# A change to a kernel

A Trainium2 kernel in raw Bass. Each change is traced through the code before it is run; then its result is given, and at the end why.

## The inputs

From the reference program:

~~~python
D_MODEL = 1024
BATCH = 1
SEQ = 256
DEPTH = 2
D_CONV_A = 512
CONV_A_WIDTH = 3
D_CONV_B = 512
CONV_B_WIDTH = 31
N_HEADS = 16
HEAD_DIM = 64
D_ATTN = N_HEADS * HEAD_DIM
BLOCK_Q = 128
N_GROUPS = 4
EXPERTS_PER_GROUP = 8
N_EXPERTS = N_GROUPS * EXPERTS_PER_GROUP
TOP_K = 2
D_EXPERT = 512
ROW_CHUNK = 256
LN_EPS = 1e-5
DEEPNORM_ALPHA = (2 * DEPTH) ** 0.25
DEEPNORM_BETA = (8 * DEPTH) ** -0.25
N_EVEN = (DEPTH + 1) // 2
N_ODD = DEPTH // 2
D_IN_EVEN = 3 * D_CONV_A + 2 * D_CONV_B
D_MIX_EVEN = D_CONV_A + D_CONV_B
RMS_EPS = 1e-6
ROPE_THETA = 500000.0
SSD_HEAD_DIM = 64
SSD_D_INNER = D_MODEL
SSD_HEADS = SSD_D_INNER // SSD_HEAD_DIM
SSD_GROUPS = 4
SSD_D_STATE = 128
SSD_CONV = 4
SSD_CHUNK = 256
SSD_CONV_DIM = SSD_D_INNER + 2 * SSD_GROUPS * SSD_D_STATE
DIL_PAIRS = ((128, 1), (512, 4), (2048, 16))
DIL_HEAD_DIM = 64
DIL_HEADS_PER_GROUP = 8
DIL_HEADS = DIL_HEADS_PER_GROUP * len(DIL_PAIRS)
DIL_QKV = DIL_HEADS * DIL_HEAD_DIM
MOBA_HEAD_DIM = 64
def setup_inputs(seed=0):
    out = dict(first_inputs(seed))
    for name, value in second_inputs(seed + 1).items():
        if name != "x":
            out[name + "_2"] = value
    return out
def setup_inputs(seed=0):
    import zlib
    import numpy as np
    out = dict(_drawn_inputs(seed))
    spreads = {}
    factors = {'even_conv_b_bias': 3.97,
     'even_norm_b_b': 7.411,
     'router_group_b': 8.0,
     'router_expert_b': 6.291,
     'even_conv_b_2': 6.188,
     'even_q_norm_2': 8.0,
     'even_k_norm_2': 8.0,
     'odd_norm_w_2': 5.751,
     'odd_q_norm_2': 8.0,
     'odd_k_norm_2': 8.0}
    for name, (base, spread) in spreads.items():
        noise = np.random.default_rng([zlib.crc32(name.encode()), seed]).standard_normal(out[name].shape)
        drawn = base * np.exp(spread * noise) if base else spread * noise
        out[name] = jnp.asarray(drawn.astype(out[name].dtype))
    for name, factor in factors.items():
        out[name] = (out[name] * factor).astype(out[name].dtype)
    return out
~~~

## The kernel

This version passes the check below. Parts that the changes do not touch are left out, as marked.

~~~python
from contextlib import ExitStack
import numpy as np
import concourse.bass as bass
from concourse import mybir
F32 = mybir.dt.float32
I32 = mybir.dt.int32
ALU = mybir.AluOpType
ACT = mybir.ActivationFunctionType
AX = mybir.AxisListType.X
P = 128
TOK = 256
D = 1024
KT = D // P
ALPHA = 4 ** 0.25
# ... lines 15 to 24 stand in the diff
HEAD_COLS = 384
# ... lines 26 to 32 stand in the diff
TURN = {name: n for n, name in enumerate(TURNS)}
def layout(items):
    at, out = 0, {}
    for name, n in items:
# ... lines 37 to 39 left out
CONST, CONST_WORDS = layout([
    ("ident", P), ("alpha", P), ("upto", P), ("ones", P), ("before", P), ("from_on", P),
    ("mean", P), ("iota", SLOTS), ("rev8", 8), ("rev4", 4), ("stick_mul", HEAD_COLS),
    ("stick_add", HEAD_COLS), ("ssd_add", HEAD_COLS), ("att_add", 4 * HEAD_COLS),
    ("cos", 16), ("sin", 16)])
PARAM, PARAM_WORDS = layout([
    ("conv_a", 4 * CONV_A), ("conv_b", 4 * CONV_B), ("conv_bb", 4), ("norm_g", 4), ("norm_b", 4),
    ("router_w", 2 * KT * 36), ("router_b", 72), ("dt_w", KT * 16), ("conv2_w", 64),
    ("conv2_b", 16), ("norm4", 8), ("norm5", 8), ("ssd_norm", 8), ("dt_b", 16), ("a_log", 16),
    ("d_skip", 16), ("qk4", 128), ("qk5", 128)])
def constants():
# ... lines 51 to 57 left out
    put("ident", row == col)
# ... lines 59 to 64 left out
    put("iota", np.broadcast_to(np.arange(SLOTS), (P, SLOTS)))
    put("rev8", np.broadcast_to(8 - np.arange(8), (P, 8)))
    put("rev4", np.broadcast_to(4 - np.arange(4), (P, 4)))
# ... lines 68 to 88 left out
def build(nc, a, out, first=0, last=5):
# ... lines 90 to 98 left out
    with ctx:
# ... lines 100 to 102 left out
        def sem(name):
            if name not in sems:
                sems[name] = ctx.enter_context(nc.semaphore(name))
            return sems[name]
# ... lines 107 to 110 left out
        xT_w = sb("xT", KT * TOK)
        ln_w = sb("ln_rows", 2 * D)
        arena = sb("arena", ARENA)
        ps = ctx.enter_context(nc.psum_tensor("ps", [P, 8, 512], F32))
        def bank(b):
            return ps[:, b, :]
        def C(name):
            return con[:, CONST[name][0]:CONST[name][1]]
        def Q(name):
            return par[:, PARAM[name][0]:PARAM[name][1]]
        class Region:
            def __init__(self, at=0, whole=None, size=ARENA):
                self.at, self.whole, self.size = at, arena if whole is None else whole, size
            def __call__(self, words, pattern=None, **dims):
# ... lines 125 to 127 left out
                return v.rearrange(pattern, **dims) if pattern else v
        ident, ones = C("ident"), C("ones")
        x = x_w[:, :].rearrange("p (t c) -> p t c", t=2)
        xT = xT_w[:, :].rearrange("p (k t) -> p k t", k=KT)
        lnr = ln_w[:, :].rearrange("p (r c) -> p r c", r=2)
        slot8 = [ring[:, s * SLOT_WORDS:(s + 1) * SLOT_WORDS].rearrange("p (k n) -> p k n", k=8)
                 for s in range(RING)]
        slot4 = [ring[:, s * SLOT_WORDS:(s + 1) * SLOT_WORDS].rearrange("p (k n) -> p k n", k=4)
                 for s in range(RING)]
        sm = Region(whole=sb("small", 640), size=640)
        stats = sm(24, "p (t n s) -> p t n s", t=2, n=2)
        mv = sm(4, "p (t s) -> p t s", t=2)
        rstd = sm(2, "p (t s) -> p t s", t=2)
        lg = sm(72, "p (t n) -> p t n", t=2)
        gm = sm(2, "p (t n) -> p t n", t=2)
        ge = sm(8, "p (t n) -> p t n", t=2)
        gate = sm(2, "p (t n) -> p t n", t=2)
        g1h = sm(8, "p (t n) -> p t n", t=2)
        tie4 = sm(8, "p (t n) -> p t n", t=2)
        picked = sm(64, "p (t g j) -> p t g j", t=2, g=4)
        el = sm(16, "p (t n) -> p t n", t=2)
        tie8 = sm(16, "p (t n) -> p t n", t=2)
        top = sm(4, "p (n t o) -> p n t o", n=2, t=2)
        one_hot = sm(32, "p (n t j) -> p n t j", n=2, t=2)
        dexp = sm(2, "p (t n) -> p t n", t=2)
        w12 = sm(4, "p (n t o) -> p n t o", n=2, t=2)
        s8 = sm(16, "p (t n) -> p t n", t=2)
# ... lines 155 to 161 stand in the diff
        cnt_i = sb("cnt_i", 1, I32)
        root_w = sb("root_w", 3 * TOK)
        x_in = sem("x_in")
        const_in = sem("const_in")
        ln_in = sem("ln_in")
        w_in = [sem(f"w_in{s}") for s in range(RING)]
        chunk_done = sem("chunk_done")
# ... lines 169 to 172 left out
        def arrive(eng, g):
            eng.wait_ge(w_in[g % RING], 16 * (g // RING + 1))
        def wait_x(eng, stage):
            if stage == first:
                eng.wait_ge(x_in, 16)
            else:
                eng.wait_ge(x_ready, stage - first)
        class Steps:
            def __init__(self, eng, name):
                self.eng, self.sem, self.n = eng, sem(name), 0
# ... lines 183 to 185 left out
            def settle(self):
                if self.n:
                    self.eng.wait_ge(self.sem, self.n)
            def settle_but(self, n):
                self.eng.wait_ge(self.sem, self.n - n)
# ... lines 191 to 194 left out
        cv_mixT = r(KT * TOK, "p (k t) -> p k t", k=KT)
# ... lines 196 to 198 left out
        cv_sq = r(4 * TOK, "p (m t) -> p m t", m=4)
        cv_a = r(3 * 4 * TOK, "p (c m t) -> p c m t", c=3, m=4)
        cv_apad = r(4 * (TOK + CONV_A - 1), "p (m t) -> p m t", m=4)
# ... lines 202 to 213 stand in the diff
        sk_qk = r(2 * KT * TOK, "p (k t) -> p k t", k=2 * KT)
        sk_v = r(2 * D, "p (t c) -> p t c", t=2)
        sk_az = r(2 * HEAD_COLS, "p (b c) -> p b c", b=2)
# ... lines 217 to 243 left out
        at_qkT = r(KT * TOK, "p (k t) -> p k t", k=KT)
# ... lines 245 to 253 left out
        def stat(n0, n, **dims):
            return at_stat[:, n0:n0 + n].rearrange(
                "p (g t h) -> p g t h" if "g" in dims else "p (t h) -> p t h", **dims)
# ... lines 257 to 271 left out
        up_v = a["expert_w_up"].rearrange("l e (k p) n -> l e p k n", p=P)
        down_v = a["expert_w_down"].rearrange("l e (k p) n -> l e p k n", p=P)
# ... lines 274 to 294 left out
        def _(sp):
            sp.dma_start(x, a["x"][0].rearrange("(t p) c -> p t c", p=P)).then_inc(x_in, 16)
            def load(g, wide, src):
                if g >= RING:
# ... lines 299 to 334 stand in the diff
                else:
                    for n, (wide, src) in enumerate(streamed(stage)):
                        load(base[stage] + n, wide, src)
            sp.wait_ge(x_ready, len(on))
            sp.dma_start(out_v, x).then_inc(sem("out_stored"), 16)
            sp.wait_ge(sem("out_stored"), 16)
        @block.gpsimd
        def _(pool):
            pool.wait_ge(const_in, 32)
            for n, stage in enumerate(on):
                if stage <= MOE1:
# ... lines 346 to 348 left out
                    for k, v in enumerate((a[f"ln_{kind}_g"], a[f"ln_{kind}_b"])):
                        pool.dma_start(lnr[:, k, :], v[stage // 2:stage // 2 + 1, :]
                                       .broadcast_to([P, D])).then_inc(ln_in, 16)
                if stage == STICK:
                    for h in range(SB_HEADS):
# ... lines 354 to 356 left out
                        pool.tensor_tensor(sk_spm[:, h % 2, :], sk_sp[:, h % 2, :],
                                           C("stick_mul"), ALU.mult).then_inc(sem("sk_spm"), 1)
        @block.tensor
        def _(pe):
            def transposes(name, src):
                for b in range(4):
                    t, kk = b // 2, b % 2
                    for j in range(4):
                        k = 4 * kk + j
                        ins = pe.transpose(bank(b)[:, j * P:(j + 1) * P],
                                           src[:, t, k * P:(k + 1) * P], ident)
# ... lines 368 to 370 left out
            def channels(g, b0):
                arrive(pe, g)
                w = slot8[g % RING]
                for m in range(4):
                    o = ps[:, b0 + m // 2, (m % 2) * TOK:(m % 2 + 1) * TOK]
                    for k in range(KT):
                        ins = pe.matmul(o, w[:, k, m * P:(m + 1) * P], xT[:, k, :],
                                        start=(k == 0), stop=(k == KT - 1))
                ins.then_inc(chunk_done, 1)
            def tokens(g, b0):
# ... lines 381 to 386 left out
                ins.then_inc(chunk_done, 1)
# ... lines 388 to 392 left out
            def output(g0, n_chunks, mixT, scale):
                residual(scale)
                for c in range(n_chunks):
                    arrive(pe, g0 + c)
                    w = slot4[(g0 + c) % RING]
                    for t in range(2):
                        for n in range(2):
                            for k in range(4):
                                ins = pe.matmul(
                                    bank(2 * t + n), mixT[:, 4 * c + k, t * P:(t + 1) * P],
                                    w[:, k, n * 512:(n + 1) * 512], start=False,
                                    stop=(c == n_chunks - 1 and k == 3), skip_group_check=True)
                    ins.then_inc(chunk_done, 1)
            def conv_mixers():
# ... lines 407 to 419 left out
                for m in range(4):
                    ins = pe.matmul(ps[:, 0, 0:TOK], C("mean"), cv_g[:, m, :],
# ... lines 422 to 424 left out
                for m in range(4):
                    ins = pe.matmul(ps[:, 1, 0:TOK], C("mean"), cv_sq[:, m, :],
# ... lines 427 to 430 left out
                output(g + 5, 2, cv_mixT, C("alpha"))
            def moe_round(tag, rnd, first_g, chunk, arrived):
                def s(name):
                    return sem(f"{tag}_{name}")
                def gather(half):
                    for k in range(4):
                        for t in range(2):
                            kk = 4 * half + k
                            ins = pe.matmul(ps[:, 6 + half, k * P:(k + 1) * P],
                                            x[:, t, kk * P:(kk + 1) * P],
# ... lines 441 to 486 stand in the diff
                                            yg[:, n * 512:(n + 1) * 512], start=False,
                                            stop=False, skip_group_check=True)
                    ins.then_inc(s("scattered"), 1)
            def experts(stage, layer):
# ... lines 491 to 493 left out
                rw = Q("router_w").rearrange("p (l k n) -> p l k n", l=2, k=KT)
                for t in range(2):
                    for k in range(KT):
                        ins = pe.matmul(ps[:, 4, t * 36:(t + 1) * 36], xT[:, k, t * P:(t + 1) * P],
                                        rw[:, layer, k, :], start=(k == 0), stop=(k == KT - 1))
                ins.then_inc(sem("logits"), 1)
                residual(C("alpha"))
                pe.wait_ge(sem("chosen"), layer_no(stage))
                pe.matmul(ps[:, 5, 0:32], C("before"), s32[:, 0, :], start=True, stop=True)
                pe.matmul(ps[:, 5, 32:64], ones, s32[:, 0, :], start=True, stop=False)
                pe.matmul(ps[:, 5, 32:64], C("before"), s32[:, 1, :], start=False, stop=True)
                pe.matmul(ps[:, 5, 64:96], ones, s32[:, 0, :], start=True, stop=False)
                pe.matmul(ps[:, 5, 64:96], ones, s32[:, 1, :], start=False, stop=True)\
                    .then_inc(sem("ranked"), 1)
                b0 = base[stage]
                def arrived(eng, i, j):
                    g = b0 + j
                    eng.wait_ge(w_in[g % RING], i * 16 + 16 * (g // RING + 1))
                moe_round(f"m{layer}", 0, b0, chunk_done, arrived)
# ... lines 513 to 524 stand in the diff
                transposes("x2", x)
                wait_T("x2")
                for c in range(4):
                    if c >= 2:
# ... lines 529 to 534 left out
                def z(h):
# ... lines 536 to 539 left out
                    k = sk_qk[p0:p0 + 64, KT + h // 2, :]
# ... lines 541 to 543 left out
                def later(h):
                    pe.wait_ge(sem("sk_spm"), h + 1)
                    b, m = 2 + h % 2, sk_spm[:, h % 2, :]
                    pe.matmul(ps[:, b, 0:TOK], C("from_on"), m[:, 0:TOK], start=True, stop=False,
                              skip_group_check=True)
                    pe.matmul(ps[:, b, P:TOK], ones, m[:, TOK:HEAD_COLS], start=False, stop=True,
                              skip_group_check=True)
                    pe.matmul(ps[:, b, TOK:HEAD_COLS], C("from_on"), m[:, TOK:HEAD_COLS],
                              start=True, stop=True).then_inc(sem("sk_later"), 1)
                def mix(h):
# ... lines 554 to 557 left out
                    pe.matmul(ps[p0:p0 + 64, b, 0:TOK], sk_v[:, 0, h * 64:(h + 1) * 64],
                              w[:, 0:TOK], start=True, stop=False, skip_group_check=True)
                    pe.matmul(ps[p0:p0 + 64, b, P:TOK], sk_v[:, 1, h * 64:(h + 1) * 64],
                              w[:, TOK:HEAD_COLS], start=False, stop=True,
                              skip_group_check=True).then_inc(sem("sk_o"), 1)
# ... lines 563 to 569 left out
                pe.wait_ge(sem("sk_oT"), KT)
# ... lines 571 to 626 left out
            def ssd_dilated():
# ... lines 628 to 669 left out
                def run_sum(h):
# ... lines 671 to 673 left out
                    pe.matmul(o, av[:, 0, h:h + 1].broadcast_to([P, P]),
                              con[:, CONST["upto"][0]:CONST["ones"][1]], start=True, stop=False,
                              skip_group_check=True)
                    pe.matmul(ps[:, 4 + h % 2, P:TOK], av[:, 1, h:h + 1].broadcast_to([P, P]),
                              C("upto"), start=False, stop=True,
                              skip_group_check=True).then_inc(sem("ss_sum"), 1)
# ... lines 680 to 707 left out
            def block_attention():
# ... lines 709 to 726 left out
                output(g + 8, 2, mixT12, ident)
# ... lines 728 to 733 left out
        def _(act):
            step = Steps(act, "act_step")
            roots = [0]
            def move_T(name, dst, scale=1.0):
                for b in (0, 2):
                    act.wait_ge(transposed, 4 * turn[name] + b + 1)
                    act.activation(dst[:, 0:4, (b // 2) * P:(b // 2 + 1) * P],
                                   bank(b).rearrange("p (k c) -> p k c", k=4), ACT.Copy,
                                   scale=scale).then_inc(moved_T, 1)
            def done(g):
                act.wait_ge(chunk_done, g + 1)
# ... lines 745 to 752 left out
            def conv_mixers():
# ... lines 754 to 758 left out
                for c in range(3):
                    done(g + 2 + c)
                    act.activation(cv_a[:, c].rearrange("p (b m) t -> p b (m t)", b=2),
                                   two_banks(4 + 2 * (c % 2)), ACT.Copy)\
# ... lines 763 to 765 left out
                for m in range(4):
                    act.activation(cv_mixT[:, 4 + m, :], cv_g[:, m, :], ACT.Silu,
                                   bias=Q("norm_b")[:, m:m + 1], scale=Q("norm_g")[:, m:m + 1])\
                        .then_inc(sem("cv_mixed"), 1)
                root(2)
# ... lines 771 to 792 stand in the diff
                act.activation(ge, ge_m, ACT.Exp).then_inc(sem("g_exp"), 1)
                act.wait_ge(sem("gap"), layer_no(stage))
                act.activation(dexp[:, :, 0], gap, ACT.Exp).then_inc(sem("d_exp"), 1)
                moe_round(f"m{layer}", 0, chunk_done, base[stage])
# ... lines 797 to 805 stand in the diff
                move_T("x2", xT)
                for c in range(4):
                    done(g + c)
                    act.activation(sk_qk[:, 4 * c:4 * c + 4].rearrange("p (b m) t -> p b (m t)", b=2),
                                   two_banks(4 + 2 * (c % 2)), ACT.Copy,
                                   scale=0.125 if c < 2 else 1.0).then_inc(sem("sk_qk"), 1)
                for c in range(2):
                    done(g + 4 + c)
                    act.activation(sk_v[:, :, c * 512:(c + 1) * 512], two_banks(4 + 2 * c),
                                   ACT.Copy).then_inc(sem("sk_v"), 1)
# ... lines 816 to 831 left out
                def move_o(pr):
                    act.wait_ge(sem("sk_o"), 2 * pr + 2)
                    act.activation(sk_mixT[:, pr, :], ps[:, 4 + pr % 2, 0:TOK], ACT.Copy)\
# ... lines 835 to 843 left out
            def attention(grp, g, lse):
                def squares(n, b):
                    act.wait_ge(chunk_done, n + 1)
# ... lines 847 to 851 left out
                act.wait_ge(chunk_done, g + 2)
                act.activation(at_v, two_banks(2), ACT.Copy).then_inc(sem("at_v"), 1)
# ... lines 854 to 888 left out
            def ssd_dilated():
# ... lines 890 to 897 left out
                for c in range(4):
                    done(g + c)
                    for m in range(4):
                        src = ps[:, 4 + 2 * (c % 2) + m // 2, (m % 2) * TOK:(m % 2 + 1) * TOK]
# ... lines 902 to 908 left out
                for m in range(16):
                    act.wait_ge(sem("ss_conv"), m + 1)
                    act.activation(xa[:, m, :], xa[:, m, :], ACT.Silu).then_inc(sem("ss_silu"), 1)
                for c in range(2):
                    done(g + 4 + c)
                    act.activation(ss_z[:, :, c * 512:(c + 1) * 512], two_banks(4 + 2 * c),
                                   ACT.Silu).then_inc(sem("ss_z"), 1)
# ... lines 916 to 938 left out
            def block_attention():
# ... lines 940 to 943 left out
                for c in range(2):
                    done(g + 6 + c)
                    act.activation(at_g5[:, :, c * 512:(c + 1) * 512], two_banks(4 - 2 * c),
                                   ACT.Silu).then_inc(sem("at_g"), 1)
# ... lines 948 to 955 left out
        def _(dve):
# ... lines 957 to 973 left out
            def inv_root(o, i, scale, eps):
                n = int(np.prod(o.shape[1:]))
                dims = {2: "p (a) -> p a", 3: "p (a b) -> p a b"}[len(o.shape)]
# ... lines 977 to 1004 left out
            def taps(src, dst, w, n, bias=None):
                for k in range(n):
                    for m in range(4):
# ... lines 1008 to 1016 left out
                        else:
                            ins = dve.tensor_scalar(dst[:, m, :], src[:, m, 0:TOK],
                                                    w[:, m * n:m * n + 1], None, mul)
                        step.add(ins)
            def conv_mixers():
# ... lines 1022 to 1025 left out
                dve.wait_ge(chunk_done, g + 2)
# ... lines 1027 to 1035 left out
                dve.sem_inc(sem("cv_convolved"), 1)
# ... lines 1037 to 1043 left out
                step.run(dve.tensor_tensor(
                    cv_g, cv_g, ps[:, 0:1, 0:TOK].broadcast_to([P, 4, TOK]), sub))
# ... lines 1046 to 1048 left out
                dve.tensor_tensor(cv_g, cv_g, cv_rstd.unsqueeze(1).broadcast_to([P, 4, TOK]), mul)\
                    .then_inc(sem("cv_normed"), 1)
                dve.wait_ge(chunk_done, g + 7)
                layer_norm(CONV)
            def first_max(values, n, rev, vmax, one):
                tie = (tie4 if n == 4 else tie8)
                rv = rev.unsqueeze(1).broadcast_to([P, 2, n])
                step.run(dve.tensor_reduce(vmax, values, AX, ALU.max))
                step.run(dve.tensor_tensor(tie, values, vmax.unsqueeze(2).broadcast_to([P, 2, n]),
                                           eq))
                step.run(dve.tensor_tensor(tie, tie, rv, mul))
                step.run(dve.tensor_reduce(gidx, tie, AX, ALU.max))
                step.run(dve.tensor_tensor(one, rv, gidx.unsqueeze(2).broadcast_to([P, 2, n]), eq))
# ... lines 1062 to 1095 stand in the diff
                dve.wait_ge(sem("logits"), no)
                rb = Q("router_b")[:, 36 * layer:36 * layer + 36]
                step.run(dve.tensor_tensor(lg, ps[:, 4, 0:72].rearrange("p (t n) -> p t n", t=2),
                                           rb.unsqueeze(1).broadcast_to([P, 2, 36]), add))
                gmax = gm[:, :, 0]
                first_max(lg[:, :, 0:4], 4, C("rev4"), gmax, g1h)
                dve.tensor_tensor(ge_m, lg[:, :, 0:4], gm.broadcast_to([P, 2, 4]), sub)\
                    .then_inc(sem("shifted"), 1)
                step.run(dve.tensor_tensor(
                    picked, lg[:, :, 4:36].rearrange("p t (g j) -> p t g j", g=4),
                    g1h.unsqueeze(3).broadcast_to([P, 2, 4, 8]), mul))
                step.run(dve.tensor_reduce(el, picked.rearrange("p t g j -> p t j g"), AX, add))
                first_max(el, 8, C("rev8"), top[:, 0, :, 0], one_hot[:, 0])
                step.run(dve.scalar_tensor_tensor(el, one_hot[:, 0], -3e38, el, mul, add))
                first_max(el, 8, C("rev8"), top[:, 1, :, 0], one_hot[:, 1])
# ... lines 1111 to 1113 left out
                four = [P, 2, 4, 8]
                def spread(o, i):
                    return dve.tensor_tensor(o.rearrange("p t (g j) -> p t g j", g=4),
                                             g1h.unsqueeze(3).broadcast_to(four),
                                             i.unsqueeze(2).broadcast_to(four), mul)
# ... lines 1119 to 1127 left out
                step.run(dve.tensor_tensor(w8, one_hot[:, 0], w12[:, 0].broadcast_to([P, 2, 8]),
                                           mul))
                step.run(dve.tensor_tensor(tie8, one_hot[:, 1], w12[:, 1].broadcast_to([P, 2, 8]),
                                           mul))
                step.run(dve.tensor_tensor(w8, w8, tie8, add))
                step.run(spread(wt32, w8))
                step.run(dve.memset(rankm, -1.0))
                dve.wait_ge(sem("ranked"), no)
                step.run(dve.scalar_tensor_tensor(
                    rankm[:, :, 0:32], ps[:, 5, 0:64].rearrange("p (t n) -> p t n", t=2), 1.0,
                    s32, add, mul))
                step.run(dve.tensor_scalar(rankm[:, :, 0:32], rankm[:, :, 0:32], -1.0, None, add))
                step.run(dve.tensor_reduce(cnt_f, ps[:, 5, 64:96], AX, ALU.max))
                dve.tensor_copy(cnt_i[:, :], cnt_f).then_inc(sem(f"m{layer}_counted"), 1)
                moe_round(f"m{layer}", 0, chunk_done, base[stage])
# ... lines 1143 to 1157 stand in the diff
                move_T("x2", xT)
                def soft(h):
                    dve.wait_ge(sem("sk_l"), h + 1)
# ... lines 1161 to 1165 left out
                def logs(h):
# ... lines 1167 to 1172 left out
                    dve.scalar_tensor_tensor(sk_arg[:, h % 2, :], sk_d[:, h % 2, :], 0.0,
                                             C("stick_add"), ALU.min, add)\
# ... lines 1175 to 1180 left out
                dve.wait_ge(chunk_done, g + 8)
                layer_norm(STICK)
            def rms_norm(no):
                dve.wait_ge(sem("h_sq"), 2 * no)
                inv_root(rstd[:, :, 0], mv[:, :, 0], 1.0 / D, RMS_EPS)
                dve.tensor_tensor(at_h, x, rstd.broadcast_to([P, 2, D]), mul)\
                    .then_inc(sem("h_ready"), 1)
            def attention(grp, out_g, gains, mask, lse):
# ... lines 1189 to 1193 left out
                for w, b in ((0, 4), (1, 6)):
                    v = at_qk[:, :, 512 * w:512 * w + 512].rearrange("p t (h d) -> p t h d", d=64)
                    step.run(dve.tensor_tensor(
                        v, two_banks(b).rearrange("p t (h d) -> p t h d", d=64),
                        at_ss[:, :, 8 * w:8 * w + 8].unsqueeze(3).broadcast_to(heads), mul))
                    gain = gains[:, 64 * w:64 * w + 64].unsqueeze(1).unsqueeze(1)
                    step.run(dve.tensor_tensor(v, v, gain.broadcast_to(heads), mul))
# ... lines 1201 to 1210 left out
                dve.sem_inc(sem("at_qk"), 1)
# ... lines 1212 to 1250 left out
            def ssd_dilated():
# ... lines 1252 to 1284 left out
                for u in range(4):
                    dve.wait_ge(sem("ss_turned"), u + 1)
                    dve.tensor_copy(ss_x[:, u // 2, (u % 2) * 512:(u % 2 + 1) * 512],
                                    bank(2 + u % 2)).then_inc(sem("ss_x"), 1)
# ... lines 1289 to 1300 left out
                dve.sem_inc(sem("ss_xdt"), 1)
# ... lines 1302 to 1366 left out
            def finish(chunks):
                dve.wait_ge(chunk_done, chunks)
                dve.tensor_copy(x.rearrange("p t (n c) -> p (t n) c", n=2), ps[:, 0:4, :])\
                    .then_inc(x_ready, 1)
            def block_attention():
# ... lines 1372 to 1384 left out
                dve.sem_inc(sem("at_gated"), 1)
# ... lines 1386 to 1445 left out
~~~

## The check

Each version is built for the chip and then run in the instruction-level simulator with its race detector on. The run must end, and the outputs must be finite and agree with the reference within bounds. A version can fail by a data race, a semaphore race, a deadlock, NaN or inf, wrong values, a read of memory that it has not written, or a refusal by the build. The simulator fills memory that was never written with NaN and refuses most reads of bytes that still belong to an earlier tile.

## Change 1, to the kernel above

~~~diff
--- before.py
+++ after.py
@@ -15,10 +15,12 @@
 LN_EPS, RMS_EPS = 1e-5, 1e-6
 NEG = -1e30
 EXPERTS, GROUPS, PER_GROUP = 32, 4, 8
-PAIRS = EXPERTS // 2
-SLOTS = 64
+QUAD = 4
+QUADS = EXPERTS // QUAD
+SLOTS = P // QUAD
 ROUNDS = TOK // SLOTS
 FFN = 512
+QUAD_CHUNKS = 3 * QUAD
 SB_HEADS = 16
 SSD_HEADS = 16
 CONV_A, CONV_B = 3, 31
@@ -26,7 +28,7 @@
 RING = 6
 SLOT_WORDS = 4096
 ARENA = 15800
-STAGE_CHUNKS = [7, 6 * PAIRS, 8, 6 * PAIRS, 19, 10]
+STAGE_CHUNKS = [7, QUAD_CHUNKS * QUADS, 8, QUAD_CHUNKS * QUADS, 19, 10]
 BASE = [sum(STAGE_CHUNKS[:n]) for n in range(len(STAGE_CHUNKS))]
 CONV, MOE0, STICK, MOE1, SSD, MOBA = range(6)
 TURNS = ["x0", "x1", "x2", "x3", "h4", "y4", "qk0", "qk1", "qk2", "h5", "qk3", "qk4"]
@@ -155,7 +157,7 @@
         w8 = sm(16, "p (t n) -> p t n", t=2)
         s32 = sm(64, "p (t n) -> p t n", t=2)
         wt32 = sm(64, "p (t n) -> p t n", t=2)
-        rankm = sm(68, "p (t n) -> p t n", t=2)
+        rankm = sm(72, "p (t n) -> p t n", t=2)
         cnt_f = sm(1)
         ge_m = sm(8, "p (t n) -> p t n", t=2)
         gap, gidx = sm(2), sm(2)
@@ -202,12 +204,13 @@
         cv_y = r(4 * TOK, "p (m t) -> p m t", m=4)
         cv_rstd = r(TOK)
         r = Region()
-        pick = r(2 * 2 * SLOTS, "p (t e s) -> p t e s", t=2, e=2)
-        pick_w = r(2 * 2 * SLOTS, "p (t e s) -> p t e s", t=2, e=2)
+        pick = r(2 * P, "p (t e s) -> p t e s", t=2, e=QUAD)
+        pick_w = r(2 * P, "p (t e s) -> p t e s", t=2, e=QUAD)
         back = r(TOK)
         xg = r(KT * P, "p (k s) -> p k s", k=KT)
-        sg = r(2 * 4 * SLOTS, "p (e c) -> p e c", e=2)
-        hid = r(4 * P, "p (k s) -> p k s", k=4)
+        sg = r(2 * P, "p (b c) -> p b c", b=2)
+        hid = r(2 * P, "p (b c) -> p b c", b=2)
+        hidT = r(QUAD * P, "p (e c) -> p e c", e=QUAD)
         yg = r(D)
         r = Region()
         sk_mixT = r(KT * TOK, "p (k t) -> p k t", k=KT)
@@ -299,36 +302,36 @@
                     sp.wait_ge(chunk_done, g - RING + 1)
                 dst = (slot8 if wide == 8 else slot4)[g % RING]
                 sp.dma_start(dst, src).then_inc(w_in[g % RING], 16)
-            def expert_chunk(layer, pair, j):
-                if j < 4:
-                    return 8, up_v[layer, 2 * pair + j // 2, :, :, (j % 2) * FFN:(j % 2 + 1) * FFN]
-                return 4, down_v[layer, 2 * pair + j - 4]
+            def expert_chunk(layer, quad, j):
+                if j < 2 * QUAD:
+                    return up_v[layer, quad * QUAD + j // 2, :, 4 * (j % 2):4 * (j % 2) + 4, :]
+                return down_v[layer, quad * QUAD + (j - 2 * QUAD)]
             def experts(stage, layer):
                 b0 = base[stage]
-                for j in range(6):
-                    load(b0 + j, *expert_chunk(layer, 0, j))
-                with sp.Fori(1, PAIRS) as i:
-                    for j in range(6):
+                for j in range(QUAD_CHUNKS):
+                    load(b0 + j, 4, expert_chunk(layer, 0, j))
+                with sp.Fori(1, QUADS) as i:
+                    for j in range(QUAD_CHUNKS):
                         g = b0 + j
-                        sp.wait_ge(chunk_done, i * 6 + (g - RING + 1))
-                        wide, src = expert_chunk(layer, i, j)
-                        sp.dma_start((slot8 if wide == 8 else slot4)[g % RING], src)\
+                        sp.wait_ge(chunk_done, i * QUAD_CHUNKS + (g - RING + 1))
+                        sp.dma_start(slot4[g % RING], expert_chunk(layer, i, j))\
                             .then_inc(w_in[g % RING], 16)
                 sp.wait_ge(sem(f"m{layer}_counted"), 1)
                 n = sp.value_load(cnt_i[0:1, :], min_val=0, max_val=TOK)
+                more_chunk = sem(f"m{layer}_more_chunk")
                 with sp.If(n > SLOTS):
-                    sp.wait_ge(chunk_done, b0 + 6 * PAIRS)
-                    def pair(i):
-                        for j in range(6):
-                            wide, src = expert_chunk(layer, i, j)
-                            sp.dma_start((slot8 if wide == 8 else slot4)[(b0 + j) % RING], src)\
-                                .then_inc(sem(f"m{layer}_more_in"), 16)
-                    pair(0)
-                    for rnd in range(ROUNDS - 1):
-                        with sp.Fori(0 if rnd else 1, PAIRS) as i:
-                            sp.wait_ge(sem(f"m{layer}_more_scattered"), i + rnd * PAIRS)
-                            pair(i)
-                    sp.wait_ge(sem(f"m{layer}_more_scattered"), (ROUNDS - 1) * PAIRS)
+                    sp.wait_ge(chunk_done, b0 + QUAD_CHUNKS * QUADS)
+                    with sp.Fori(0, ROUNDS - 1) as rnd:
+                        with sp.If(n - rnd * SLOTS > SLOTS):
+                            with sp.Fori(0, QUADS) as i:
+                                for j in range(QUAD_CHUNKS):
+                                    if j == RING:
+                                        sp.wait_ge(more_chunk, rnd * (QUAD_CHUNKS * QUADS)
+                                                   + i * QUAD_CHUNKS + RING)
+                                    sp.dma_start(slot4[(b0 + j) % RING], expert_chunk(layer, i, j))\
+                                        .then_inc(sem(f"m{layer}_more_in"), 16)
+                                sp.wait_ge(more_chunk, rnd * (QUAD_CHUNKS * QUADS)
+                                           + i * QUAD_CHUNKS + QUAD_CHUNKS)
             for stage in on:
                 if stage in (MOE0, MOE1):
                     experts(stage, stage // 2)
@@ -441,46 +444,65 @@
                                             pick[:, t].rearrange("p e s -> p (e s)"),
                                             start=(t == 0), stop=(t == 1))
                     ins.then_inc(s("gathered"), 1)
-                n1, n2 = (PAIRS + 1) * rnd, PAIRS * rnd
+                n1, n2 = rnd * (QUADS + 1), rnd * QUADS
                 pe.wait_ge(s("picked"), n1 + 1)
                 gather(1)
                 gather(0)
-                with pe.Fori(0, PAIRS) as i:
-                    pe.wait_ge(s("xg_moved"), i * 2 + (2 * n1 + 2))
-                    for e in range(2):
+                with pe.Fori(0, QUADS) as i:
+                    def up(e):
+                        if e >= 2:
+                            pe.wait_ge(s("hidden"), i * QUAD + (n2 * QUAD + e - 1))
                         for half in range(2):
                             j = 2 * e + half
                             arrived(pe, i, j)
-                            w = slot8[(first_g + j) % RING]
-                            for m in range(4):
-                                c = (4 * half + m) * SLOTS
-                                for k in range(KT):
-                                    ins = pe.matmul(ps[:, 4 + e, c:c + SLOTS],
-                                                    w[:, k, m * P:(m + 1) * P],
-                                                    xg[:, k, e * SLOTS:(e + 1) * SLOTS],
-                                                    start=(k == 0), stop=(k == KT - 1))
+                            w = slot4[(first_g + j) % RING]
+                            for k in range(4):
+                                for q in range(QUAD):
+                                    ins = pe.matmul(
+                                        ps[q * SLOTS:(q + 1) * SLOTS, 4,
+                                           (e % 2) * TOK:(e % 2 + 1) * TOK]
+                                        .rearrange("p (g n) -> p g n", g=2),
+                                        xg[:, 4 * half + k, e * SLOTS:(e + 1) * SLOTS],
+                                        w[:, k, :].rearrange("p (g n) -> p g n", g=2)
+                                        [:, :, q * P:(q + 1) * P],
+                                        start=(j % 2 == 0 and k == 0), stop=(j % 2 == 1 and k == 3),
+                                        skip_group_check=True)
                             ins.then_inc(chunk, 1)
+                    def turn_hidden(e):
+                        pe.wait_ge(s("hidden"), i * QUAD + (n2 * QUAD + e + 1))
+                        if e >= 2:
+                            pe.wait_ge(s("hidden_turned"), i * QUAD + (n2 * QUAD + e - 1))
+                        pe.transpose(ps[:, 5, (e % 2) * P:(e % 2 + 1) * P], hid[:, e % 2, :],
+                                     ident).then_inc(s("turning"), 1)
+                    pe.wait_ge(s("xg_moved"), i * 2 + (n1 * 2 + 2))
+                    for e in range(QUAD):
+                        up(e)
+                        if e:
+                            turn_hidden(e - 1)
                     pe.wait_ge(s("weighted"), i + (n2 + 1))
                     for t in range(2):
-                        ins = pe.transpose(ps[:, 6, t * P:(t + 1) * P],
+                        ins = pe.transpose(ps[:, 5, TOK + t * P:TOK + (t + 1) * P],
                                            pick_w[:, t].rearrange("p e s -> p (e s)"), ident)
                     ins.then_inc(s("turned"), 1)
                     pe.wait_ge(s("picked"), i + (n1 + 2))
                     gather(1)
-                    pe.wait_ge(s("back_moved"), i + (n2 + 1))
                     gather(0)
-                    pe.wait_ge(s("hidden"), i * 2 + (2 * n2 + 2))
-                    for e in range(2):
-                        arrived(pe, i, 4 + e)
-                        w = slot4[(first_g + 4 + e) % RING]
+                    turn_hidden(QUAD - 1)
+                    pe.wait_ge(s("xg_moved"), i * 2 + (n1 * 2 + 4))
+                    pe.wait_ge(s("hidden_turned"), i * QUAD + (n2 * QUAD + QUAD))
+                    for e in range(QUAD):
+                        arrived(pe, i, 2 * QUAD + e)
+                        w = slot4[(first_g + 2 * QUAD + e) % RING]
                         for n in range(2):
                             for k in range(4):
-                                ins = pe.matmul(ps[e * SLOTS:(e + 1) * SLOTS, 4 + n, :],
-                                                hid[:, k, e * SLOTS:(e + 1) * SLOTS],
+                                ins = pe.matmul(ps[e * SLOTS:(e + 1) * SLOTS, 6 + n, :],
+                                                hidT[:, e, k * SLOTS:(k + 1) * SLOTS],
                                                 w[:, k, n * 512:(n + 1) * 512],
-                                                start=(k == 0), stop=(k == 3))
+                                                start=(k == 0), stop=(k == 3),
+                                                skip_group_check=True)
                         ins.then_inc(chunk, 1)
-                    pe.wait_ge(s("yg_moved"), i * 2 + (2 * n2 + 2))
+                    pe.wait_ge(s("yg_moved"), i * 2 + (n2 * 2 + 2))
+                    pe.wait_ge(s("back_moved"), i + (n2 + 1))
                     for t in range(2):
                         for n in range(2):
                             ins = pe.matmul(bank(2 * t + n), back[:, t * P:(t + 1) * P],
@@ -513,12 +535,14 @@
                 pe.wait_ge(sem(f"m{layer}_counted"), 1)
                 n = pe.value_load(cnt_i[0:1, :], min_val=0, max_val=TOK)
                 with pe.If(n > SLOTS):
-                    for rnd in range(ROUNDS - 1):
-                        def more(eng, i, j):
-                            if j == 0:
-                                eng.wait_ge(sem(f"m{layer}_more_in"),
-                                            i * 96 + 96 * (rnd * PAIRS + 1))
-                        moe_round(f"m{layer}_more", rnd, b0, sem(f"m{layer}_more_chunk"), more)
+                    with pe.Fori(0, ROUNDS - 1) as rnd:
+                        with pe.If(n - rnd * SLOTS > SLOTS):
+                            def more(eng, i, j):
+                                if j % RING == 0:
+                                    eng.wait_ge(sem(f"m{layer}_more_in"),
+                                                rnd * (16 * QUAD_CHUNKS * QUADS)
+                                                + i * (16 * QUAD_CHUNKS) + 16 * (j + RING))
+                            moe_round(f"m{layer}_more", rnd, b0, sem(f"m{layer}_more_chunk"), more)
             def stick_breaking():
                 g = base[STICK]
                 wait_x(pe, STICK)
@@ -771,22 +795,29 @@
             def moe_round(tag, rnd, chunk, first_chunk):
                 def s(name):
                     return sem(f"{tag}_{name}")
-                n1, n2 = (PAIRS + 1) * rnd, PAIRS * rnd
+                n1, n2 = rnd * (QUADS + 1), rnd * QUADS
                 def move_xg(count):
                     act.wait_ge(s("gathered"), count)
                     act.activation(xg[:, 4:8, :], ps[:, 7, :].rearrange("p (k s) -> p k s", k=4),
                                    ACT.Copy).then_inc(s("xg_moved"), 1)
-                move_xg(2 * n1 + 1)
-                with act.Fori(0, PAIRS) as i:
-                    for e in range(2):
-                        act.wait_ge(chunk, i * 6 + (first_chunk + 2 * e + 2))
-                        act.activation(sg[:, e, :], ps[:, 4 + e, 0:4 * SLOTS], ACT.Silu)\
-                            .then_inc(s("silu"), 1)
+                move_xg(n1 * 2 + 1)
+                with act.Fori(0, QUADS) as i:
+                    def move_hidden(e):
+                        act.wait_ge(s("turning"), i * QUAD + (n2 * QUAD + e + 1))
+                        act.activation(hidT[:, e, :], ps[:, 5, (e % 2) * P:(e % 2 + 1) * P],
+                                       ACT.Copy).then_inc(s("hidden_turned"), 1)
+                    for e in range(QUAD):
+                        act.wait_ge(chunk, i * QUAD_CHUNKS + (first_chunk + 2 * e + 2))
+                        act.activation(sg[:, e % 2, :], ps[:, 4, (e % 2) * TOK:(e % 2) * TOK + P],
+                                       ACT.Silu).then_inc(s("silu"), 1)
+                        if e:
+                            move_hidden(e - 1)
                     act.wait_ge(s("turned"), i + (n2 + 1))
-                    act.activation(back, ps[:, 6, 0:TOK], ACT.Copy).then_inc(s("back_moved"), 1)
-                    move_xg(i * 2 + (2 * n1 + 3))
-                    act.wait_ge(chunk, i * 6 + (first_chunk + 6))
-                    act.activation(yg[:, 0:512], bank(4), ACT.Copy).then_inc(s("yg_moved"), 1)
+                    act.activation(back, ps[:, 5, TOK:], ACT.Copy).then_inc(s("back_moved"), 1)
+                    move_xg(i * 2 + (n1 * 2 + 3))
+                    move_hidden(QUAD - 1)
+                    act.wait_ge(chunk, i * QUAD_CHUNKS + (first_chunk + QUAD_CHUNKS))
+                    act.activation(yg[:, 0:512], bank(6), ACT.Copy).then_inc(s("yg_moved"), 1)
             def experts(stage, layer):
                 move_T(f"x{stage}", xT)
                 act.wait_ge(sem("shifted"), layer_no(stage))
@@ -797,9 +828,10 @@
                 act.wait_ge(sem(f"m{layer}_counted"), 1)
                 n = act.value_load(cnt_i[0:1, :], min_val=0, max_val=TOK)
                 with act.If(n > SLOTS):
-                    for rnd in range(ROUNDS - 1):
-                        moe_round(f"m{layer}_more", rnd, sem(f"m{layer}_more_chunk"),
-                                  6 * PAIRS * rnd)
+                    with act.Fori(0, ROUNDS - 1) as rnd:
+                        with act.If(n - rnd * SLOTS > SLOTS):
+                            moe_round(f"m{layer}_more", rnd, sem(f"m{layer}_more_chunk"),
+                                      rnd * (QUAD_CHUNKS * QUADS))
                 root(2)
             def stick_breaking():
                 g = base[STICK]
@@ -1062,34 +1094,34 @@
             def moe_round(tag, rnd, chunk, first_chunk):
                 def s(name):
                     return sem(f"{tag}_{name}")
-                n1, n2 = (PAIRS + 1) * rnd, PAIRS * rnd
-                places = C("iota").unsqueeze(1).unsqueeze(1).broadcast_to([P, 2, 2, SLOTS])
-                def choose(pair2):
-                    rk = rankm[:, :, pair2].unsqueeze(3).broadcast_to([P, 2, 2, SLOTS])
+                n1, n2 = rnd * (QUADS + 1), rnd * QUADS
+                dims = [P, 2, QUAD, SLOTS]
+                places = C("iota").unsqueeze(1).unsqueeze(1).broadcast_to(dims)
+                def choose(four):
+                    rk = rankm[:, :, four].unsqueeze(3).broadcast_to(dims)
                     dve.tensor_tensor(pick, places, rk, eq).then_inc(s("picked"), 1)
                 def move_xg(count):
                     dve.wait_ge(s("gathered"), count)
                     dve.tensor_copy(xg[:, 0:4, :], ps[:, 6, :].rearrange("p (k s) -> p k s", k=4))\
                         .then_inc(s("xg_moved"), 1)
-                choose(slice(0, 2))
-                move_xg(2 * n1 + 2)
-                with dve.Fori(0, PAIRS) as i:
-                    dve.wait_ge(s("gathered"), i * 2 + (2 * n1 + 2))
-                    wt = wt32[:, :, bass.ds(i * 2, 2)].unsqueeze(3)\
-                        .broadcast_to([P, 2, 2, SLOTS])
+                choose(slice(0, QUAD))
+                move_xg(n1 * 2 + 2)
+                with dve.Fori(0, QUADS) as i:
+                    dve.wait_ge(s("gathered"), i * 2 + (n1 * 2 + 2))
+                    wt = wt32[:, :, bass.ds(i * QUAD, QUAD)].unsqueeze(3).broadcast_to(dims)
                     dve.tensor_tensor(pick_w, pick, wt, mul).then_inc(s("weighted"), 1)
                     dve.wait_ge(s("weighted"), i + (n2 + 1))
-                    choose(bass.ds(i * 2 + 2, 2))
-                    for e in range(2):
-                        dve.wait_ge(s("silu"), i * 2 + (2 * n2 + e + 1))
-                        dve.tensor_tensor(hid[:, :, e * SLOTS:(e + 1) * SLOTS],
-                                          sg[:, e].rearrange("p (k s) -> p k s", k=4),
-                                          ps[:, 4 + e, 4 * SLOTS:].rearrange(
-                                              "p (k s) -> p k s", k=4), mul)\
+                    choose(bass.ds(i * QUAD + QUAD, QUAD))
+                    for e in range(QUAD):
+                        dve.wait_ge(s("silu"), i * QUAD + (n2 * QUAD + e + 1))
+                        if e >= 2:
+                            dve.wait_ge(s("turning"), i * QUAD + (n2 * QUAD + e - 1))
+                        dve.tensor_tensor(hid[:, e % 2, :], sg[:, e % 2, :],
+                                          ps[:, 4, (e % 2) * TOK + P:(e % 2 + 1) * TOK], mul)\
                             .then_inc(s("hidden"), 1)
-                    move_xg(i * 2 + (2 * n1 + 4))
-                    dve.wait_ge(chunk, i * 6 + (first_chunk + 6))
-                    dve.tensor_copy(yg[:, 512:], bank(5)).then_inc(s("yg_moved"), 1)
+                    move_xg(i * 2 + (n1 * 2 + 4))
+                    dve.wait_ge(chunk, i * QUAD_CHUNKS + (first_chunk + QUAD_CHUNKS))
+                    dve.tensor_copy(yg[:, 512:], bank(7)).then_inc(s("yg_moved"), 1)
             def experts(stage, layer):
                 no = layer_no(stage)
                 move_T(f"x{stage}", xT)
@@ -1143,15 +1175,16 @@
                 dve.wait_ge(sem(f"m{layer}_counted"), 1)
                 n = dve.value_load(cnt_i[0:1, :], min_val=0, max_val=TOK)
                 with dve.If(n > SLOTS):
-                    dve.wait_ge(sem(f"m{layer}_scattered"), PAIRS)
-                    for rnd in range(ROUNDS - 1):
-                        dve.tensor_scalar(rankm, rankm, -float(SLOTS), None, add)\
-                            .then_inc(sem(f"m{layer}_more_lowered"), 1)
-                        dve.wait_ge(sem(f"m{layer}_more_lowered"), rnd + 1)
-                        moe_round(f"m{layer}_more", rnd, sem(f"m{layer}_more_chunk"),
-                                  6 * PAIRS * rnd)
-                    dve.wait_ge(sem(f"m{layer}_more_scattered"), PAIRS * (ROUNDS - 1))
-                dve.wait_ge(sem(f"m{layer}_scattered"), PAIRS)
+                    dve.wait_ge(sem(f"m{layer}_scattered"), QUADS)
+                    with dve.Fori(0, ROUNDS - 1) as rnd:
+                        with dve.If(n - rnd * SLOTS > SLOTS):
+                            dve.tensor_scalar(rankm, rankm, -float(SLOTS), None, add)\
+                                .then_inc(sem(f"m{layer}_more_lowered"), 1)
+                            dve.wait_ge(sem(f"m{layer}_more_lowered"), rnd + 1)
+                            moe_round(f"m{layer}_more", rnd, sem(f"m{layer}_more_chunk"),
+                                      rnd * (QUAD_CHUNKS * QUADS))
+                            dve.wait_ge(sem(f"m{layer}_more_scattered"), rnd * QUADS + QUADS)
+                dve.wait_ge(sem(f"m{layer}_scattered"), QUADS)
                 layer_norm(stage)
             def stick_breaking():
                 g = base[STICK]
~~~

### Trace

1. Hunks in order.
- Constants: `SLOTS = P // QUAD` = 32, `QUADS` = 8, `QUAD_CHUNKS` = 12, `ROUNDS` = 8. `STAGE_CHUNKS` keeps 96 per MoE stage.
- `rankm` grows from 68 to 72 words, which is 2 x 36.
- Arena: new shapes for `pick`, `pick_w`, `sg`, `hid`, and a new `hidT`.
- SP: 12 chunks per quad, all in `slot4`. The overflow path becomes a loop over `rnd` with `more_chunk` waits.
- PE round: up-projection into quarters of bank 4, transposes in bank 5, down-projection in banks 6 and 7.
- PE overflow call: new `more` waits.
- ACT round and call: `move_hidden`, `back` from bank 5, `yg` from bank 6.
- DVE round and call: `choose` over four experts, `hid` by parity, `yg` from bank 7, a per-round wait on scattered.

2. Shapes of the up-projection. A chunk is `up_v[layer, quad * QUAD + j // 2, :, 4 * (j % 2):4 * (j % 2) + 4, :]`, so 4 k-tiles x 1024 columns = 4096 words, exactly `SLOT_WORDS`. The stationary operand is `xg[:, 4 * half + k, e * SLOTS:(e + 1) * SLOTS]`, [128, 32]. The moving view is [128, 2, 128], and the output is 32 partitions starting at 0, 32, 64 or 96 by 256 columns. Columns 0:128 hold the gate and 128:256 the up part. `hid` becomes [(q s), c]. Its transpose gives `hidT[:, e, k*32:(k+1)*32]` for features 128k + c, which matches row block k of `down_v`. The arithmetic agrees.

3. Accumulation flags in bank 4. `start=(j % 2 == 0 and k == 0)` fires once per q, each in its own quadrant, and the Trainium skill (PSUM page) makes the cleared region bank x quadrant. For e=1 it clears bits left by e=0, whose sums are finished. Only data matters there, and data is kept. In banks 6 and 7 each expert e starts in its own quadrant, so those groups are sound too.

4. Space and padding. Arena words: 256+256+256+1024+256+256+512+1024 = 3840 of 15800. In `small`, the growth is four words; the sum of the visible allocations before it plus the tail stays below 640: 24+4+2+72+2+8+2+8+8+64+16+16+4+32+2+4+16 = 284, then 16+64+64+72+1+8+4 = 229, giving 513. The last `choose` reads `rankm[:, :, 32:36]`, inside 36 columns and written by `step.run(dve.memset(rankm, -1.0))`.

5. Ring arrivals in the main round. SP loads chunk j of quad i into `slot4[g % RING]` with g = b0 + j, and increments `w_in[g % RING]` by 16. With 12 chunks and RING = 6, every slot receives two loads per quad, hence 32 per trip. The PE waits through the unchanged function `eng.wait_ge(w_in[g % RING], i * 16 + 16 * (g // RING + 1))`. Does that still count the right load?
- MoE0, b0 = 7, i=0, j=0: g=7, slot 1, loads so far are chunks 1 and 7, needing 32. The wait asks 32. Right.
- i=0, j=6: g=13, slot 1, needs 48. The wait asks 48. Right.
- i=1, j=0: the actual chunk is 19, in slot 1 after 1, 7 and 13, needing 64. The wait asks 16 + 32 = 48, already met by chunk 13.
- i=1, j=6: chunk 25 needs 80, and the wait asks 64.
- i=7, j=0: chunk 91 needs 16 x 16 = 256, and the wait asks 112 + 32 = 144.
The previous code had six chunks per trip, for which i*16 was exact. Now the threshold lags more with each trip.

6. Could another wait order chunk 19's DMA before the PE's read of slot 1? SP issues it after `sp.wait_ge(chunk_done, i * QUAD_CHUNKS + (g - RING + 1))` = 12 + 2 = 14, meaning chunk 13 has been consumed. That orders the DMA after old reads, but not before new ones. Between chunk 13 and the up-projection of quad 1, the PE waits on `hidden`, `turning` chains, `xg_moved`, `yg_moved` and `back_moved`. All of these come from ACT, DVE or PE; none is incremented by the DMA. Hence the matmul of i=1, j=0 reads `slot4[1]` while the DMA may still be writing it. The read is unordered with that write on every schedule: a data race.

7. The damage also reaches SP. Since `chunk_done` can now advance past a chunk that has not landed, chunk 31 may be issued into slot 1 while chunk 25 is in flight. Both increment the same semaphore, so a semaphore race is possible as well, but it arises only after the first unordered read. If the timing happened to keep loads ahead, values would be right; the detector judges order, so that is no rescue.

8. Bank 4 sharing. After `up(0)` increments `chunk` to the value ACT needs, the PE goes directly to `up(1)`; the `hidden` wait exists only for `e >= 2`. ACT meanwhile runs `act.activation(sg[:, e % 2, :], ps[:, 4, 0:128], ACT.Silu)` and DVE reads columns 128:256. The PE writes columns 256:512 of the same bank on all four quadrants. The bytes are disjoint, yet the Trainium skill (PSUM page) says two engines on one bank and quadrant collide even at disjoint columns. No wait separates `up(1)` from silu(0), so this is a second unordered access of the same class, at trip 0. `turn_hidden(1)` against `move_hidden(0)` in bank 5 has the same form.

9. Buffer reuse otherwise. `hid[:, e % 2]` is rewritten at e>=2 after `turning` of e-2. `sg[:, e % 2]` at e=2 follows chunk e=2, whose `up(2)` waited for hidden(0). Banks 6 and 7 for the down-projection follow `xg_moved` i*2+n1*2+4, both movers. `back` is consumed by the scatter before the next trip's `turned`. These hold.

10. Overflow path. `more` waits at j=0 for 16*6 and at j=6 for 16*12, plus 192 per quad and 1536 per round, matching its own semaphore. SP waits for `more_chunk` at six and at twelve. The four engines share the condition `n - rnd * SLOTS > SLOTS`, and DVE waits for `rnd * QUADS + QUADS` scatters before lowering `rankm` again. This part closes; the correct per-quad stride here contrasts with step 5.

11. Weighing. No cycle appears, because the faulty waits are too low rather than too high. Operand shapes look legal. The PE's weight reads from quad 1 onward lack an ordering with the DMA that fills the slot, certain in structure on every schedule. The bank 4 overlap is met even earlier if disjoint columns of a bank are checked, and it has the same letter. A semaphore race ranks behind. The forecast is a data race.

Verdict before the run: it fails with a data race (chance of passing: 3 in 100).

### Result

The version failed with a data race.

~~~text
PsumBankConflict: PSUM bank conflict (core 0): Activation READ(ps) and the earlier PE WRITE(ps) both use PSUM bank 4, partitions 0-31, and nothing orders them: the earlier instruction is PE instruction #318 and engine Activation is only synchronized with PE instructions through #309.
Prior Instruction I-1095 :  PE Matmult out=[dt.float32@ps_set+2304:[[4096, 32], [1, 256]]] in=[dt.float32@ring_set+14336:[[24576, 128], [512, 2], [1, 128]], dt.float32@arena_set+1056:[[15800, 128], [1, 32]]] start_tensor_calc=False stop_tensor_calc=False tile_size=(128, 32) tile_position=(0, 0) 
Current Instruction I-3979 : ACT Activation wait:S[chunk_done]>=R[Activation_tmp_3976] out=[dt.float32@arena_set+1792:[[15800, 128], [1, 128]]] in=[dt.float32@ps_set+2048:[[4096, 128], [1, 128]], 0, 1, 0] func=ActivationFunctionType.Silu  update:S[m0_silu]++1
~~~

## Trying a fix

Step 8 found this fault: Activation I-3979 reads bank 4, partitions 0-31, against PE instruction #318 of up(1), with Activation synchronized only through #309. Waits must part the engines by bank, not column half; bank 5 needs them too. Step 5's arrival stride is mended as well.

~~~diff
--- before.py
+++ after.py
@@ -451,6 +451,6 @@
                 with pe.Fori(0, QUADS) as i:
                     def up(e):
-                        if e >= 2:
-                            pe.wait_ge(s("hidden"), i * QUAD + (n2 * QUAD + e - 1))
+                        if e:
+                            pe.wait_ge(s("hidden"), i * QUAD + (n2 * QUAD + e))
                         for half in range(2):
                             j = 2 * e + half
@@ -471,6 +471,6 @@
                     def turn_hidden(e):
                         pe.wait_ge(s("hidden"), i * QUAD + (n2 * QUAD + e + 1))
-                        if e >= 2:
-                            pe.wait_ge(s("hidden_turned"), i * QUAD + (n2 * QUAD + e - 1))
+                        if e:
+                            pe.wait_ge(s("hidden_turned"), i * QUAD + (n2 * QUAD + e))
                         pe.transpose(ps[:, 5, (e % 2) * P:(e % 2 + 1) * P], hid[:, e % 2, :],
                                      ident).then_inc(s("turning"), 1)
@@ -481,4 +481,5 @@
                             turn_hidden(e - 1)
                     pe.wait_ge(s("weighted"), i + (n2 + 1))
+                    pe.wait_ge(s("hidden_turned"), i * QUAD + (n2 * QUAD + QUAD - 1))
                     for t in range(2):
                         ins = pe.transpose(ps[:, 5, TOK + t * P:TOK + (t + 1) * P],
@@ -488,4 +489,5 @@
                     gather(1)
                     gather(0)
+                    pe.wait_ge(s("back_moved"), i + (n2 + 1))
                     turn_hidden(QUAD - 1)
                     pe.wait_ge(s("xg_moved"), i * 2 + (n1 * 2 + 4))
@@ -503,5 +505,4 @@
                         ins.then_inc(chunk, 1)
                     pe.wait_ge(s("yg_moved"), i * 2 + (n2 * 2 + 2))
-                    pe.wait_ge(s("back_moved"), i + (n2 + 1))
                     for t in range(2):
                         for n in range(2):
@@ -531,5 +532,6 @@
                 def arrived(eng, i, j):
                     g = b0 + j
-                    eng.wait_ge(w_in[g % RING], i * 16 + 16 * (g // RING + 1))
+                    eng.wait_ge(w_in[g % RING],
+                                i * (16 * (QUAD_CHUNKS // RING)) + 16 * (g // RING + 1))
                 moe_round(f"m{layer}", 0, b0, chunk_done, arrived)
                 pe.wait_ge(sem(f"m{layer}_counted"), 1)
~~~

Each up(e) now follows hidden(e-1), so silu and the product leave bank 4 first. In bank 5 every transpose follows the ACT copy before it, and the last one follows back_moved. Arrival waits grow by 32 per trip, matching two loads per slot. The added waits could close a cycle, but ACT and DVE reach each awaited copy or product using only earlier PE work. A fault in the overflow loop or left-out lines is the remaining risk. Chance of passing: 85 in 100.

The patched version passed the check.

The run confirms that the patched version is free of the reported conflict; it was not run on a chip. The added waits cure the bank faults, but give up the overlap of `up(e + 1)` with the `Silu` and product of e. While both parities share bank 4, waits are needed. One bank per parity, as in the older `ps[:, 4 + e, ...]`, would also part them, but here bank 5 holds the transposes, so these would need another place. Bank 5 and arrival hunks were not tested alone.

## Why change 1 failed

The rule is in the message and the PSUM page of the Trainium skill: order by bank and quadrant, even at disjoint columns. The kernel before the change used `ps[:, 4 + e, ...]`, one bank per expert, so `up(1)` needed no wait for the first `Silu`.

A chip would be harmed if the accesses overlap: the PSUM page measured `PSUM_COLLISION`, status 1004, and wrong reads for this pairing.

The trace in hindsight. Step 8 decided it. The list of PE waits in step 6 is inexact: the PE does not wait on `turning` itself (it waits on `hidden_turned`), and the list omits `weighted`, `picked` and the `w_in` waits for chunks 14 to 18; the DMA does increment the `w_in` semaphores, though on other slots than chunk 19's. Steps 5 and 6 led with another fault, which stood in the same version: for b0 = 7, trip 1, j=0 needs 64 while the wait asks 48. No run shows that race. The patched version removes it with `i * (16 * (QUAD_CHUNKS // RING))`, 32 per trip, giving 32 + 32 = 64. The bank 5 clash between `turn_hidden(1)` and `move_hidden(0)`, also named in step 8, is not reported by the failing run and is gone too. The result settles the doubt left in step 11: disjoint columns of one bank are checked.

To carry over. When a change packs two alternating PSUM buffers into halves of one bank, check in each quadrant that any two accesses by different engines are ordered, whichever halves they touch: PE writes against ScalarE and VectorE reads or writes, and ScalarE against VectorE, reads against reads included.
